# A change to a kernel

A Trainium2 kernel in raw Bass. Each change is traced through the code before it is run; then its result is given, and at the end why.

## The inputs

From the reference program:

~~~python
D_MODEL = 1024
BATCH = 1
SEQ = 512
DEPTH = 2
N_MIXERS = 2
N_A_LAYERS = (DEPTH + 1) // 2
N_B_LAYERS = DEPTH // 2
DIL_CONFIGS = ((128, 1), (512, 4), (2048, 16))
N_GROUPS = len(DIL_CONFIGS)
A_HEADS = 8
A_HEAD_DIM = 128
A_WIDTH = A_HEADS * A_HEAD_DIM
A_QKV_COLS = 3 * N_GROUPS * A_WIDTH
B_HEADS = 8
Q_LORA = 256
KV_LORA = 128
NOPE_DIM = 128
ROPE_DIM = 64
V_DIM = 128
QK_DIM = NOPE_DIM + ROPE_DIM
B_IN_COLS = Q_LORA + KV_LORA + ROPE_DIM
D_FF = 4 * D_MODEL
ROPE_THETA = 10000.0
EPS = 1e-6
Q_BLOCK = 128
NEG_FILL = -1e30
POOL_WINDOWS = (2, 4, 8, 16)
N_POOL_GROUPS = 4
POOL_GROUP_DIM = D_MODEL // 16
POOL_WIDTH = N_POOL_GROUPS * POOL_GROUP_DIM
HEAD_DIM = 64
N_Q_HEADS = D_MODEL // 128
N_KV_HEADS = 2
GROUP = N_Q_HEADS // N_KV_HEADS
Q_WIDTH = N_Q_HEADS * HEAD_DIM
KV_WIDTH = N_KV_HEADS * HEAD_DIM
WINDOW = 128
ROT_DIM = HEAD_DIM // 4
ROPE_THETA_2 = 500000.0
CONV_WIDTH = D_MODEL // 4
CONV_K = 3
N_BRANCHES = 3
FFN_K = 3
ALPHA = (2 * DEPTH) ** 0.25
def setup_inputs(seed=0):
    out = dict(first_inputs(seed))
    for name, value in second_inputs(seed + 1).items():
        if name != "x":
            out[name + "_2"] = value
    return out
def setup_inputs(seed=0):
    import zlib
    import numpy as np
    out = dict(_drawn_inputs(seed))
    spreads = {}
    factors = {'a_q_gain': 6.308,
     'a_k_gain': 5.762,
     'b_q_a_gain': 8.0,
     'b_kv_a_gain': 2.864,
     'b_q_gain': 8.0,
     'b_k_gain': 8.0,
     'pool_scale_2': 2.824,
     'attn_sinks_2': 59.568}
    for name, (base, spread) in spreads.items():
        noise = np.random.default_rng([zlib.crc32(name.encode()), seed]).standard_normal(out[name].shape)
        drawn = base * np.exp(spread * noise) if base else spread * noise
        out[name] = __import__('jax').numpy.asarray(drawn.astype(out[name].dtype))
    for name, factor in factors.items():
        out[name] = (out[name] * factor).astype(out[name].dtype)
    return out
~~~

## The kernel

This version passes the check below. Parts that the changes do not touch are left out, as marked.

~~~python
from contextlib import ExitStack, contextmanager
import numpy as np
import concourse.bass as bass
from concourse import mybir
F32 = mybir.dt.float32
F32R = mybir.dt.float32r
BF16 = mybir.dt.bfloat16
I32 = mybir.dt.int32
ALU = mybir.AluOpType
ACT = mybir.ActivationFunctionType
AX_X = mybir.AxisListType.X
P = 128
S = 512
# ... lines 14 to 30 left out
H_SCALE = 64.0 ** -0.5
# ... lines 32 to 34 left out
C_IDENT, C_ONES, C_MEAN, C_HALF, C_SWAP = (P * n for n in range(5))
# ... lines 36 to 42 left out
L_POOL, L_CONV, L_LN1G, L_LN1B, L_LN2G, L_LN2B, L_SINK = 0, 2, 8, 16, 24, 32, 40
# ... lines 44 to 46 left out
N_LALL = N_LPAR + 2 * P
# ... lines 48 to 53 left out
    for pair in range(1, M_STEPS // M_PER):
        if j == m_round_at(pair) + lag:
            return pair
H_PARTS = ((0, 3), (3, 2), (5, 2), (7, 4))
H_TWIST = {3: 2, 5: 2, 7: 2}
H_STEPS = 16
H_PAIRS = H_STEPS // 2
# ... lines 61 to 67 stand in the diff
H_LAYER = dict(slab=120, group=32 + 2 * len(H_PARTS) + H_SUMS + len(H_GATES) + 1, split=4 + 8 + 8 + 2 * UP_SETS + 8, att=16, hl=1, sq=16, ln=2, ts=2,
               up=UP_SETS - H_SUMS, tw=2 * H_SUMS)
def paired(first):
    return first in H_TWIST and first != H_PARTS[-1][0]
class Pos:
    def __init__(self, n, terms=()):
        self.n, self.terms = n, tuple(terms)
# ... lines 75 to 78 left out
    def times(self, k):
        return Pos(self.n * k, [(per * k, i) for per, i in self.terms])
    def value(self, k=0):
        v = self.n + k
        for per, i in self.terms:
            v = i * per + v
        return v
# ... lines 86 to 91 left out
class Counts:
    NAMES = ("slab", "group", "split", "sq", "qk", "att", "ts", "hl", "ln", "up", "pre", "tw")
    def __init__(self):
        self.at = {name: Pos(0) for name in self.NAMES}
    def take(self, name, k=1):
        at = self.at[name]
        self.at[name] = at + k
        return at
    @contextmanager
    def stage(self, **adds):
        start = dict(self.at)
        yield
        for name in self.NAMES:
            went = self.at[name].n - start[name].n
            assert went in (0, adds.get(name, 0)), (name, went, adds)
            self.at[name] = start[name] + adds.get(name, 0)
    @contextmanager
    def loop(self, eng, runs, adds):
        start = dict(self.at)
        with eng.Fori(0, runs) as i:
            for name in self.NAMES:
                self.at[name] = start[name].inside(adds.get(name, 0), i)
            with self.stage(**adds):
                yield i
        for name in self.NAMES:
            self.at[name] = start[name] + runs * adds.get(name, 0)
# ... lines 118 to 120 left out
            yield i
def staggered(steps, lags, *pieces):
    for j in range(steps + max(lags)):
        for lag, piece in zip(lags, pieces):
# ... lines 125 to 131 stand in the diff
def block_program(nc, n_slabs, x_in, weights, consts, tables, masks_a, swaps_a, gains, table_h, layer_in, posn, out):
    with ExitStack() as ctx:
        def sb(name, shape, dt=F32):
            return ctx.enter_context(nc.sbuf_tensor(name, shape, dt))
        def sem(name):
            return ctx.enter_context(nc.semaphore(name))
# ... lines 138 to 140 left out
        MH = sb("MH", [P, KT, S], F32R)
        ML = sb("ML", [P, KT, S], F32R)
# ... lines 143 to 147 left out
        lpar = sb("lpar", [P, N_LALL])
# ... lines 149 to 155 left out
        def tiles(at, n=1):
            return arena[:, at * S:(at + n) * S]
        def tiles3(at, n):
            return tiles(at, n).rearrange("p (n s) -> p n s", s=S)
        ident, ones = cst[:, C_IDENT:C_IDENT + P], cst[:, C_ONES:C_ONES + P]
# ... lines 161 to 170 left out
        sq_hi, sq_lo = MH[:, 6:8, :], ML[:, 6:8, :]
        rs = tiles3(11, 4)
        rsn = tiles(13)
        sq_first = tiles3(18, 8)
        sq_late = (tiles(8), tiles(9), tiles(10), tiles(14))
        xg, t1, t2 = tiles(15), tiles(16), tiles(17)
        hf = tiles3(15, NHF)
        rs_first = tiles(36)
        warm = tiles(36)
        relu = tiles3(18, 2)
        prob = tuple(tiles(18 + n) for n in range(6)) + tuple(
# ... lines 182 to 209 left out
        x_sum = [tiles(at, 2).rearrange("p (n t) -> p n t", n=4) for at in (40, 5, 7, 9)]
        t_raw = tiles(13, 4).rearrange("p (m j c) -> p m j c", m=4, j=2)
        t_hi, t_lo = (tuple(tiles_r(at + 8 * n, 4).rearrange("p (m j c) -> p m j c", m=4, j=2)
                            for n in range(2)) for at in (18, 22))
        tw_ffn, tw_up = (tiles(at, 3).rearrange("p (n t) -> p n t", t=256) for at in (40, 9))
        tw_out, up_out = tiles3(40, 2), tiles3(9, 2)
        hf2 = tiles3(11, 2)
        cosH, sinH = tiles(0), tiles(1)
        invc = tiles3(2, 2)
        mask_h = arena[:, 4 * S:4 * S + 256]
        posf = tiles(22)
# ... lines 221 to 232 left out
        up_y, up_silu, up_hf = tiles3(5, 2), tiles(7), tiles(8)
        up_raw = [tiles(at, 2).rearrange("p (n t) -> p n t", t=S) for at in (26, 28, 30, 32)]
        rest = arena_r[:, 12 * S:18 * S].rearrange("p (n t) -> p n t", t=S)[:, 0:6:5, :]
        up_sums = [(MH[:, 6:8, :], ML[:, 6:8, :])] + [
            tuple(tiles_r(at, 2).rearrange("p (n t) -> p n t", t=S) for at in pair) for pair in ((34, 36), (38, 40))] + [
            (tiles_r(42, 2).rearrange("p (n t) -> p n t", t=S), rest)]
        XT4 = XT[:, :, :].rearrange("p (n k) s -> p n k s", k=2)
        gx_raw = [tiles(at, 2).rearrange("p (n t) -> p n t", t=256) for at in (24, 26, 28, 30)]
        gx = [(HH[:, 0:KT:2, 256:S], HL[:, 0:KT:2, 256:S])] + [
            tuple(tiles_r(at, 2).rearrange("p (n t) -> p n t", t=256) for at in pair)
            for pair in ((32, 34), (36, 38), (40, 42))]
        g_raw = [tiles(at, 2).rearrange("p (m c) -> p m c", c=256) for at in (20, 22)]
        g_hi, g_lo = ([tiles_r(at, 2).rearrange("p (m c) -> p m c", c=256) for at in pair] for pair in ((28, 24), (30, 26)))
        c_raw = [tiles(at, 2).rearrange("p (m c) -> p m c", c=256) for at in (5, 7)]
        c_hi, c_lo = ([tiles_r(at, 2).rearrange("p (m c) -> p m c", c=256) for at in pair] for pair in ((36, 42), (38, 13)))
        gy_raw = [tiles(at, 2).rearrange("p (n t) -> p n t", t=256) for at in (13, 18, 20, 22)]
        gy = [tuple(x[:, 2 * m:2 * m + 2, :].rearrange("p a (b t) -> p (a b) t", t=256) for x in (MH, ML)) for m in range(4)]
        tw_conv = [tiles(at, 3).rearrange("p (n t) -> p n t", t=256) for at in (18, 20)]
        tw_gate, gate_out = tiles(13, 3).rearrange("p (n t) -> p n t", t=256), tiles3(13, 2)
        CP = 2 + S
        cx = arena[:, 24 * S:24 * S + 2 * CP].rearrange("p (n s) -> p n s", s=CP)
        qh = tiles3(27, 5)
# ... lines 255 to 262 stand in the diff
        t1H, t2H = tiles(40), tiles(41)
        turn1, turn2 = tiles3(9, 2), tiles3(40, 2)
        ps = ctx.enter_context(nc.psum_tensor("ps", [P, 8, S], F32))
        psf = ps[:, :, :].rearrange("p b s -> p (b s)")
# ... lines 267 to 282 left out
        att_s, att_m, att_e, att_n = sem("att_s"), sem("att_m"), sem("att_e"), sem("att_n")
# ... lines 284 to 286 left out
        att_t, att_c, att_o, att_h = sem("att_t"), sem("att_c"), sem("att_o"), sem("att_h")
        lat_taken = sem("lat_taken")
        mp_gained, mp_copied, mp_rope = sem("mp_gained"), sem("mp_copied"), sem("mp_rope")
        mp_turned, kr_gained, kr_turned = sem("mp_turned"), sem("kr_gained"), sem("kr_turned")
        lat_sq, lat_sum, lat_rs = sem("lat_sq"), sem("lat_sum"), sem("lat_rs")
        mp_proj, mp_sq, mp_added, mp_sum = sem("mp_proj"), sem("mp_sq"), sem("mp_added"), sem("mp_sum")
        mp_rs, mp_done, mp_v, mp_free, mp_low = sem("mp_rs"), sem("mp_done"), sem("mp_v"), sem("mp_free"), sem("mp_low")
# ... lines 294 to 300 stand in the diff
        gt_sum, gt_gate = sem("gt_sum"), sem("gt_gate")
        gy_sum, gy_hi, gy_done = sem("gy_sum"), sem("gy_hi"), sem("gy_done")
        gx_sum, gx_hi, gx_done = sem("gx_sum"), sem("gx_hi"), sem("gx_done")
        vt_ready, vt_turned = sem("vt_ready"), sem("vt_turned")
# ... lines 305 to 330 left out
        def h_width(n):
            return P if n == 0 else 2 * P
        def h_steps(pair):
            return [(s, 2 * (pair % 2) + s) for s in range(2)]
        def h_stat(pair, kind):
            at = 20 * (pair % 2) + 4 * H_STATS.index(kind)
            return col[:, at:at + 4]
        def h_turned(g, at, n):
            base = h_bank(g, 6) * S + at
            return psf[:, base:base + n]
        def h_out(g):
            base = h_bank(g, 7) * S
            return psf[:, base:base + 2 * P]
# ... lines 344 to 377 left out
        def wait_set_free(eng, g):
            eng.wait_ge(acc_free[g.mod(2)], g.div(2).times(FREE).value(FREE))
        def wait_taken(eng, g, parts=FREE):
            eng.wait_ge(acc_free[g.mod(2)], g.div(2).times(FREE).value(FREE + parts))
        def wait_used(eng, slab):
            eng.wait_ge(w_used, slab.value(1 + SLOTS))
# ... lines 384 to 427 left out
        def _(act):
# ... lines 429 to 432 left out
            def high_part(s, w=SLAB):
                n = s.mod(SLOTS)
                act.wait_ge(w_load[n], s.div(SLOTS).times(16).value(16))
# ... lines 436 to 458 left out
            def write_high(dst, src, s):
                act.wait_ge(split_src, s.value(1))
                act_f(dst, src, ACT.Copy).then_inc(split_hi, 1)
            def first_norm(gain):
# ... lines 463 to 471 left out
                def first_high(slab):
                    act.wait_ge(w_load[slab], 16)
                    act.wait_ge(w_used, slab + 1)
                    act_f(wh[:, slab, :], raw[:, slab, :], ACT.Copy).then_inc(w_hi, 1)
# ... lines 476 to 496 left out
                act_f(ones_r[:, :], ones, ACT.Copy).then_inc(ones_ready, 1)
# ... lines 498 to 554 left out
            def a_copies(g, tset, first):
                for t in (first, first + 1):
                    act_f(qk[:, 4 * tset + t, :], bank(g, t), ACT.Copy).then_inc(qk_kept, 1)
# ... lines 558 to 575 left out
            def a_next(g, n, q):
                here, s = c.take("group"), c.take("slab", 4)
# ... lines 578 to 592 left out
            def a_turned(pair, g, unit):
                act.wait_ge(ap_t, 8 * pair + unit + 1)
                act_f(pT[:, unit % 2, :], bank(g, unit % 2), ACT.Copy).then_inc(ap_c, 1)
            def a_high(pair, g, hd):
                act.wait_ge(ap_o, 2 * pair + hd + 1)
                act_f(MH[:, 2 * pair + hd, :], a_out(g, hd), ACT.Copy).then_inc(ap_h, 1)
            def a_finish(pair, g):
                here, s = c.take("group"), c.take("slab", 4)
# ... lines 601 to 613 left out
            def a_pair(pair, before, second):
# ... lines 615 to 626 left out
                act_f(vA[:, :, :], ps[:, 4 * g.mod(2):4 * g.mod(2) + 4, :], ACT.Copy).then_inc(acc_free[g.mod(2)], FREE)
# ... lines 628 to 636 left out
                act_f(vB[0:64, 1:5, :], src[64:P], ACT.Copy).then_inc(ap_v, 1)
                high_parts(s + (SLOTS + 1), 1)
                return g
            def twist_high(k):
                act.wait_ge(raw_taken, raw_read(TWIST_UNITS[k]))
                act_f(t_hi[k % 2], t_raw, ACT.Copy).then_inc(tw_hi, 1)
            def twist_copy(k, g, tw):
                act.wait_ge(tw_first, k + 1)
                act_f(tw[:, 5], tw_bank(g, 0)[:, 0], ACT.Copy).then_inc(tw_copied, 1)
            def twist_square(k, i, sp):
# ... lines 647 to 651 left out
                act_f(MH[:, 2 * i:2 * i + 2, :], tw_out, ACT.Square).then_inc(split_hi, 2)
            def scaled_highs(last_up, layer):
# ... lines 654 to 656 left out
                act_f(HH[:, 1:KT:2, 256:S], XS[:, 1:KT:2, 256:S], ACT.Copy).then_inc(xs_hi, 1)
            def sum_high(n, layer):
# ... lines 659 to 663 left out
                act_f(dst, x_sum[n], ACT.Copy).then_inc(xs_hi, 1)
            def ffn(between, layer):
                s0, k0 = c.at["slab"], c.take("tw", 12).n
                def first_quarter():
                    for half in range(2):
                        g, last = set_of(4, *((enter_scale, 3) if half == 0 else ()))
                        s = c.take("split", 4)
                        for t in range(4):
# ... lines 672 to 677 left out
                            act_f(MH[:, 4 * half + t, :], relu[:, t % 2, :], ACT.Square).then_inc(split_hi, 1)
# ... lines 679 to 714 left out
            before = None
            for pair in range(A_HEADS // 2):
                with c.stage(**A_PAIR):
                    before = a_pair(pair, before, second)
# ... lines 719 to 755 left out
            def m_key_high(b, pair, h):
                act_f(k_hi[pair % 2][h], ps[:, b, :], ACT.Copy).then_inc(mn_hi, 1)
# ... lines 758 to 835 left out
            def m_copy(j):
                act.wait_ge(att_t, (a + j).value(1))
                act_f(pTM[:, j % 2, :], ps[:, 2, :], ACT.Copy).then_inc(att_c, 1)
            def m_exp(j):
                act.wait_ge(att_m, (a + j).value(1))
                act_f(smM[j % 3], smM[j % 3], ACT.Exp, scale=q_scale(j), bias=col[:, 2 + j % 2:3 + j % 2],
                      accum_out=col[:, 4 + j % 2:5 + j % 2]).then_inc(att_e, 1)
            def m_high(j):
                act.wait_ge(att_o, (a + j).value(1))
                act_f(MH[:, j // 4, (j % 4) * P:(j % 4 + 1) * P], m_out(j), ACT.Copy).then_inc(att_h, 1)
# ... lines 846 to 861 left out
            def copy_high(s, first, g):
                for t in range(4):
                    wait_taken(act, g, t + 1)
                    act_f(HH[:, first + t, :], XT[:, first + t, :], ACT.Copy).then_inc(split_hi, 1)
# ... lines 866 to 872 left out
            def closing(nslab, beta, end=False):
# ... lines 874 to 898 left out
                if end:
                    act_f(t2H, bank(gl, 1), ACT.Copy, scale=-1.0).then_inc(off_ready, 1)
                for k, at in enumerate(HALVES):
                    act.wait_ge(ln_var, ln.times(2).value(k + 1))
# ... lines 903 to 925 left out
            def up_sum_highs(n):
                for m in range(4):
                    act.wait_ge(up_sum, n + m + 1)
                    act_f(up_sums[m][0], up_raw[m], ACT.Copy).then_inc(up_hi, 1)
            def gate_high(u):
# ... lines 931 to 934 left out
                act_f(t_hi_u, t_raw_u, ACT.Copy).then_inc(gt_hi, 1)
            def gate_sum_high(layer, m):
                act.wait_ge(gx_sum, 4 * layer + m + 1)
                act_f(gx[m][0], gx_raw[m], ACT.Copy).then_inc(gx_hi, 1)
            def set_slab():
                high_parts(c.take("slab") + SLOTS, 1)
            def gate_twisted(k, before):
                g, s, u = c.take("group", 2), c.take("slab", 4), 2 * k
                for i in range(2):
# ... lines 944 to 947 left out
                    act_f(tw_gate[:, 5], tw_bank(g + i, 0)[:, 0], ACT.Copy).then_inc(gt_copied, 1)
# ... lines 949 to 951 left out
                    if i == 0:
                        wait_taken(act, before)
# ... lines 954 to 1037 left out
            for layer in turns(c, DEPTH2, H_LAYER):
                hl = c.take("hl")
                g, last = set_of(4, done=2 if layer else 0)
                act.wait_ge(h_ready, hl.value(1))
                act.dma_start(lpar[:, :], layer_in[layer]).then_inc(layer_load, 16)
                wait_used(act, last)
                for dst, t in ((u[:, 0, 16:UP], 0), (u[:, 1, 16:UP], 1), (xc[:, 0, :], 2), (xc[:, 1, :], 3)):
                    act_f(dst, bank(g, t), ACT.Copy).then_inc(acc_free[g.mod(2)], 1)
                for m in range(4):
                    act.wait_ge(gy_sum, 4 * layer + m + 1)
                    act_f(gy[m][0], gy_raw[m], ACT.Copy).then_inc(gy_hi, 1)
                g, last = set_of(2)
                wait_used(act, last)
                act_f(qh[:, 4, :], bank(g, 0), ACT.Copy).then_inc(acc_free[g.mod(2)], 1)
                act_f(vtH, bank(g, 1), ACT.Copy).then_inc(vt_ready, 1)
                gkv = g
                def values_out():
                    act.wait_ge(vt_turned, hl.value(1))
                    vps = bank(gkv, 2).rearrange("p (t s) -> p t s", s=P)
                    act_f(vzH[:, 0, :, 0:64], vps[:, :, 0:64], ACT.Copy).then_inc(acc_free[gkv.mod(2)], 1)
                    act_f(vzH[:, 1, :, 64:P], vps[:, :, 64:P], ACT.Copy).then_inc(acc_free[gkv.mod(2)], 2)
# ... lines 1059 to 1065 left out
                for t in range(4):
                    act_f(qh[:, t, :], bank(g, t), ACT.Copy).then_inc(acc_free[g.mod(2)], 1)
                high_parts(s + 7, 1)
                g, s = c.take("group", 2), c.take("slab", 4)
                for i in range(2):
# ... lines 1071 to 1074 left out
                    act_f(tw_conv[i][:, 5], tw_bank(g + i, 0)[:, 0], ACT.Copy).then_inc(gt_copied, 1)
# ... lines 1076 to 1078 left out
                gate, s = c.take("group"), c.take("slab", 4)
                g = c.take("group")
                act.wait_ge(layer_load, hl.times(16).value(16))
                for t in range(2):
                    act.wait_ge(mix_done, hl.times(2).value(t + 1))
                    act_f(pooled[:, t, :], bank(g, t), ACT.Identity, scale=lpar[:, L_POOL + t:L_POOL + t + 1])\
# ... lines 1085 to 1087 left out
                for t in range(2):
                    act_f(MH[:, t, :], pooled[:, t, :], ACT.Copy).then_inc(split_hi, 1)
                log_and_exp()
                def gate_slab(n, low, half):
                    n, at = (s + (SLOTS + n)).mod(SLOTS), slice(512 * half, 512 * half + 512)
                    if not low:
                        act_f(wh[:, n, at], raw[:, n, at], ACT.Copy)
# ... lines 1095 to 1098 left out
                a = c.take("att", H_STEPS)
                def exps(pair, s, n):
                    if s == 0:
                        act.wait_ge(att_m, (a + 2 * pair).value(2))
                        act_f(h_stat(pair, "sink"), h_stat(pair, "gap"), ACT.Exp)
# ... lines 1104 to 1110 stand in the diff
                def turned(j):
                    w = 2 * P if j % 4 == 0 else 4 * P
                    act.wait_ge(att_t, (a + j).value(1))
                    act_f(pTH[:, j % 2, 0:w], h_turned(gate, 0, w), ACT.Copy).then_inc(att_c, 1)
# ... lines 1115 to 1153 stand in the diff
                    act_f(sg[:, t, :], sg[:, t, :], ACT.Sigmoid).then_inc(gate_ready, 1)
                merged = c.at["split"]
                for half in range(2):
                    for b, k in enumerate((1, 2, 1)):
                        if half or b:
                            before = c.at["group"] + (-1)
                            if (half, b) in H_GATES:
                                gate_twisted(10 * layer + 2 + 2 * H_GATES.index((half, b)), before)
                            else:
# ... lines 1163 to 1167 left out
                                wait_taken(act, before)
# ... lines 1169 to 1189 left out
        def _(pe):
            c = Counts()
            mm = nc.tensor.matmul
            def wait_low(s):
                slot, turns = s.mod(SLOTS), s.div(SLOTS)
                if slot >= FIRST_LOW:
                    pe.wait_ge(w_lo[slot], turns.times(16).value(16))
                elif turns.terms or turns.n:
                    pe.wait_ge(w_lo[slot], turns.times(16).value(0))
# ... lines 1199 to 1217 left out
            def features(nslab, xh, xl, ready, first=0, n_tiles=4, width=512, per_slab=2, between=None, at=1, inside=None,
                         high_ready=None, each_bank=False):
                n_k = nslab * per_slab
                def body(g, slot, k, kt):
# ... lines 1222 to 1247 left out
                    for t in range(n_tiles):
                        if each_bank and kt == 0:
                            pe.wait_ge(acc_free[g.mod(2)], g.div(2).times(FREE).value(t + 1))
# ... lines 1251 to 1456 left out
            before = None
            for pair in range(A_HEADS // 2):
                with c.stage(**A_PAIR):
                    if pair:
                        before = a_pair(pair, nothing, nothing, None, before)
                    else:
                        before = a_pair(pair, split_ready(s1), split_ready(s2), first_norm, before)
            def heads_ready(kt):
                if kt >= 6:
                    wait_taken(pe, before, 2 * (kt - 5))
# ... lines 1467 to 1559 left out
            def m_transpose(j):
                if j > 0:
                    pe.wait_ge(att_c, (a + j).value(0))
                pe.wait_ge(att_n, (a + j).value(1))
# ... lines 1564 to 1566 left out
            def m_output(j):
# ... lines 1568 to 1570 left out
                pe.wait_ge(att_c, (a + j).value(1))
# ... lines 1572 to 1616 left out
            def closing(nslab, xh, xl, end=False):
# ... lines 1618 to 1656 left out
                for k, b in enumerate((2, 0)):
                    pe.wait_ge(ln_sum, ln.times(2).value(k + 1))
                    mm(bank(gl, b)[:, HALVES[k]], mean_w, sq8[KT - 1][:, HALVES[k]], start=True, stop=True)\
                        .then_inc(ln_ms, 1)
                if end:
# ... lines 1662 to 1665 left out
                    for dst in kept:
                        mm(dst, ident, t2H, start=False, stop=True).then_inc(centred, 1)
# ... lines 1668 to 1715 left out
            for layer in turns(c, DEPTH2, H_LAYER):
                hl = c.take("hl")
# ... lines 1718 to 1720 left out
                def turn_values(g):
                    pe.wait_ge(vt_ready, hl.value(1))
                    for t in range(4):
                        op = nc.tensor.transpose(bank(g, 2)[:, t * P:(t + 1) * P], vtH[:, t * P:(t + 1) * P], ident)
# ... lines 1725 to 1730 left out
                gate, s = c.take("group"), c.take("slab", 4)
                a = c.take("att", H_STEPS)
                def gate_tiles(first, n):
                    for i in range(first, first + n):
# ... lines 1735 to 1738 left out
                        for w, x in ((wh, HH), (wh, HL), (wl, HH)):
                            op = mm(bank(gate, t), w[:, slot, at:at + P], x[:, kt, :],
                                    start=(kt == 0 and w is wh and x is HH), stop=(kt == KT - 1 and w is wl))
# ... lines 1742 to 1744 left out
                def mix():
                    g = c.take("group")
                    wait_set_free(pe, g)
                    pe.wait_ge(layer_load, hl.times(16).value(16))
                    for t in range(2):
                        pe.wait_ge(pool_ready, hl.times(2).value(t + 1))
                        mm(bank(g, t), lpar[:, L_MIX + t * P:L_MIX + (t + 1) * P], pooled[:, t, :], start=True, stop=True)\
                            .then_inc(mix_done, 1)
                def scores(pair):
                    t = pair // 2
                    if pair == 0:
                        pe.wait_ge(qh_done, hl.times(5).value(5))
                        pe.wait_ge(mix_taken, hl.times(2).value(2))
                    else:
                        pe.wait_ge(att_m, (a + 2 * pair).value(0))
                    for s, n in h_steps(pair):
                        keys = slice(max(n - 1, 0) * P, (n + 1) * P)
                        for h in range(2):
                            rows = slice(64 * h, 64 * h + 64)
                            op = mm(h_scores(gate, s, h, h_width(n)), qh[rows, t, n * P:(n + 1) * P], kH[rows, keys],
                                    start=True, stop=True)
                    op.then_inc(att_s, 2)
                def transpose(j):
                    if j > 0:
# ... lines 1769 to 1781 stand in the diff
                                at, cols = (h * per + k) * P, slice(64 * h, 64 * h + 64)
                                op = mm(h_out(gate)[cols, s * P:(s + 1) * P], vzH[:, h, n - per + 1 + k, cols],
                                        pTH[:, s, at:at + P], start=(k == 0), stop=(k == per - 1))
                    op.then_inc(att_o, 2)
                wait_set_free(pe, gate)
# ... lines 1787 to 1804 stand in the diff
                branches = ((1, 0, split_ready(s4)), (2, 2, nothing), (1, 6, split_ready(s4 + 2)))
                for half in range(2):
                    for b, (k, at, ready) in enumerate(branches):
                        if (half, b) in H_GATES:
# ... lines 1809 to 1815 left out
                        features(k, MH, ML, ready, first=at, each_bank=not half and not b)
# ... lines 1817 to 1822 left out
                closing(sets, MH, ML, layer == DEPTH2 - 1)
        @block.vector
        def _(dve):
# ... lines 1826 to 2049 left out
            def twist_raw(k, s):
                n = s.mod(SLOTS)
                for m in range(2):
                    dve.wait_ge(w_load[n + m], s.div(SLOTS).times(16).value(16))
# ... lines 2054 to 2065 left out
            def gate_raw(u, s):
                n, (t, _, _) = s.mod(SLOTS), unit(u)
                dve.wait_ge(w_load[n], s.div(SLOTS).times(16).value(16))
# ... lines 2069 to 2127 left out
            def twist_hidden(i, sp):
                dve.wait_ge(split_hi, sp.value(2 * i + 2))
                at = slice(2 * i, 2 * i + 2)
                v.tensor_tensor(ML[:, at, :], hf2, MH[:, at, :], ALU.subtract).then_inc(split_done, 2)
# ... lines 2132 to 2157 left out
            def ffn(after_first, layer):
# ... lines 2159 to 2171 left out
                def first_quarter():
                    for half in range(2):
# ... lines 2174 to 2180 left out
                        for t in range(5):
# ... lines 2182 to 2189 left out
                            if t >= 1:
                                dve.wait_ge(split_hi, (s + t).value(0))
                                v.tensor_tensor(ML[:, 4 * half + t - 1, :], hf[:, (t - 1) % NHF, :],
                                                MH[:, 4 * half + t - 1, :], ALU.subtract).then_inc(split_done, 1)
# ... lines 2194 to 2235 left out
            def normed(t, tile):
                dve.wait_ge(lat_rs, 1 + t // 2)
                return v.scalar_tensor_tensor(out=tile, in0=lat[:, t, :], scalar=par[:, gains3[t]:gains3[t] + 1],
                                              in1=rs[:, t // 2, :], op0=ALU.mult, op1=ALU.mult)
# ... lines 2240 to 2338 left out
            def m_top(j):
# ... lines 2340 to 2349 left out
                v.tensor_scalar(col[:, 2 + j % 2:3 + j % 2], col[:, j % 2:j % 2 + 1], q_scale(j), -1.0, ALU.mult, ALU.mult)\
                    .then_inc(att_m, 1)
            m_bottom = normalise_row(S, smM)
            def m_normalise(j):
                dve.wait_ge(att_e, (a + j).value(1))
                m_bottom(j).then_inc(att_n, 1)
            def m_low(j):
                dve.wait_ge(att_h, (a + j).value(1))
                at = slice((j % 4) * P, (j % 4 + 1) * P)
                v.tensor_tensor(ML[:, j // 4, at], m_out(j), MH[:, j // 4, at], ALU.subtract).then_inc(mp_low, 1)
# ... lines 2360 to 2400 left out
            def closing(nslab, scale, gamma, beta, end=False):
# ... lines 2402 to 2426 left out
                for t in range(4, KT):
                    if t == KT - 1:
                        break
                    dve.wait_ge(ln_tile, ln.times(3).value(t - 3))
# ... lines 2431 to 2461 left out
                def variance(k, b):
                    at = HALVES[k]
                    dve.wait_ge(ln_ms, ln.times(2).value(k + 1))
# ... lines 2465 to 2508 left out
            def up_twisted(first, sets, more):
                k, s, sp = c.take("tw", 2 * sets).n, c.at["slab"], c.take("split", 2 * sets)
                def low_part(i):
                    dve.wait_ge(split_hi, (sp + i).value(1))
                    v.tensor_tensor(ML[:, i, :], up_hf, MH[:, i, :], ALU.subtract).then_inc(split_done, 1)
# ... lines 2514 to 2549 left out
            def up_part(first, sets):
# ... lines 2551 to 2563 left out
                for k in range(n_twist, sets):
# ... lines 2565 to 2570 left out
                    for w in (1, 0):
                        for t in range(4):
                            if w:
                                dve.wait_ge(y_ready, n.times(4).value(t + 1))
# ... lines 2575 to 2580 left out
                    def make(t, tile):
                        dve.wait_ge(silu_ready, n.times(2).value(t + 1))
# ... lines 2583 to 2592 left out
            for layer in turns(c, DEPTH2, H_LAYER):
                hl, hl_slab = c.take("hl"), c.at["slab"]
# ... lines 2595 to 2617 left out
                def turned(tiles, taken):
                    n = len(tiles)
                    x = qh[:, tiles[0]:tiles[0] + n, :]
                    cos, sin = (table.unsqueeze(1).broadcast_to((P, n, S)) for table in (cosH, sinH))
                    wait_taken(dve, *taken)
                    v.stream_shuffle(turn2[:, 0:n, :], x, HALF_TURN)
                    v.tensor_tensor(turn1[:, 0:n, :], x, cos, ALU.mult)
                    dve.drain()
                    v.tensor_tensor(turn2[:, 0:n, :], turn2[:, 0:n, :], sin, ALU.mult)
                    dve.drain()
# ... lines 2628 to 2631 left out
                def rope_queries(t, n):
                    turned(range(t, t + n), (gq, t + n))
# ... lines 2634 to 2652 left out
                gate, _ = skip_set(4)
                c.take("group")
                wait_taken(dve, g0)
                dve.wait_ge(layer_load, hl.times(16).value(16))
# ... lines 2657 to 2659 left out
                for w in (2, 1, 0):
                    for t in range(2):
                        tap = lpar[:, L_CONV + 2 * w + t:L_CONV + 2 * w + t + 1]
# ... lines 2663 to 2670 left out
                def mixed_lows():
                    for t in range(2):
                        dve.wait_ge(split_hi, (p + t).value(1))
                        v.tensor_tensor(ML[:, t, :], pooled[:, t, :], MH[:, t, :], ALU.subtract).then_inc(split_done, 1)
                def gated():
                    for t in range(2):
                        v.tensor_tensor(hfH[:, t, :], gb[:, t, :], cy[:, t, :], ALU.mult).then_inc(split_src, 1)
                def gated_lows():
# ... lines 2679 to 2685 stand in the diff
                    held(dve, dve_held)
# ... lines 2687 to 2736 stand in the diff
                        v.tensor_tensor(HL[:, t, :], mg[:, t, :], HH[:, t, :], ALU.subtract).then_inc(split_done, 1)
                gate_input_sums(gx_raw, gx_sum)
                merged, u0 = c.at["split"], UNITS * layer + 4
                for half in range(2):
                    for b, k in enumerate((1, 2, 1)):
# ... lines 2742 to 2760 left out
                        else:
                            dve.wait_ge(gate_ready, hl.times(4).value(4))
# ... lines 2763 to 2815 left out
    for pair in range(A_HEADS // 2):
# ... lines 2817 to 2832 left out
    for pair in range(B_HEADS // 2):
# ... lines 2834 to 2940 left out
        for at, name in ((L_LN1G, "ln1_g_2"), (L_LN1B, "ln1_b_2"), (L_LN2G, "ln2_g_2"), (L_LN2B, "ln2_b_2")):
# ... lines 2942 to 2974 left out
~~~

## The check

Each version is built for the chip and then run in the instruction-level simulator with its race detector on. The run must end, and the outputs must be finite and agree with the reference within bounds. A version can fail by a data race, a semaphore race, a deadlock, NaN or inf, wrong values, a read of memory that it has not written, or a refusal by the build. The simulator fills memory that was never written with NaN and refuses most reads of bytes that still belong to an earlier tile.

## Change 1, to the kernel above

~~~diff
--- before.py
+++ after.py
@@ -61,7 +61,7 @@
 H_STATS = ("most", "less", "sum", "sink", "gap")
 HALVES = (slice(0, 256), slice(256, 512))
 HALF_TURN = [i + 8 if i < 8 else i - 8 if i < 16 else i for i in range(32)]
-GATE_LEAD = 10
+GATE_LEAD = 9
 END_ORDER = (0, 1, 2, 4, 5, 6, 7, 3)
 H_SUMS = sum(H_TWIST.values())
 H_GATES = ((0, 2), (1, 0), (1, 1), (1, 2))
@@ -125,7 +125,9 @@
             if 0 <= j - lag < steps:
                 piece(j - lag)
 def gate_tiles_at(pair):
-    return (4, 0, 0) if pair == 0 else (3, 0, 0) if pair == 1 else (1, 1, 0) if pair < H_PAIRS else (1, 1, 1)
+    ends = {0: (3, 0, 0), 1: (4, 0, 0), 2: (0, 2, 1), 3: (0, 1, 1), H_PAIRS: (0, 1, 2), H_PAIRS + 1: (0, 1, 1),
+            H_PAIRS + 2: (2, 0, 0)}
+    return ends.get(pair, (0, 1, 0))
 def add_waits(eng, sem, pos, k=0):
     if pos.terms or pos.n + k > 0:
         eng.wait_ge(sem, pos.value(k))
@@ -255,8 +257,7 @@
         kH = tiles(32)
         vzH = tiles(34, 2).rearrange("p (h t s) -> p h t s", h=2, s=P)
         vtH = tiles(36)
-        smH = tuple(tiles(at) for at in (36, 37, 38, 15))
-        out_raw = tiles(41)
+        smH = tuple(tiles(at) for at in (36, 37, 38, 15, 42, 43))
         pTH = tiles3(39, 2)
         rsH, dsq = tiles(37), tiles(38)
         sq8 = tuple(tiles(at) for at in (20, 21, 22, 23, 21, 13, 14, 15))
@@ -294,7 +295,6 @@
         mn_hi, mn_low = sem("mn_hi"), sem("mn_low")
         ang_ready, trig_ready = sem("ang_ready"), sem("trig_ready")
         pool_ready, mix_done, mix_taken = sem("pool_ready"), sem("mix_done"), sem("mix_taken")
-        low_done = sem("low_done")
         qh_done = sem("qh_done")
         gate_ready, att_out = sem("gate_ready"), sem("att_out")
         gt_hi, gt_low, gt_first, gt_copied = sem("gt_hi"), sem("gt_low"), sem("gt_first"), sem("gt_copied")
@@ -1104,7 +1104,7 @@
                     w = h_width(n)
                     for h in range(2):
                         at = slice(2 * s + h, 2 * s + h + 1)
-                        p = smH[(2 * pair + s) % 4][:, h * w:(h + 1) * w]
+                        p = smH[(2 * pair + s) % 6][:, h * w:(h + 1) * w]
                         op = act_f(p, p, ACT.Exp, scale=H_SCALE, bias=h_stat(pair, "less")[:, at],
                                    accum_out=h_stat(pair, "sum")[:, at])
                     op.then_inc(att_e, 1)
@@ -1115,39 +1115,37 @@
                 def high(pair):
                     act.wait_ge(att_o, (a + 2 * pair).value(2))
                     at = slice(2 * (pair % 2) * P, 2 * (pair % 2) * P + 2 * P)
-                    if pair >= 2:
-                        act.wait_ge(low_done, hl.times(H_STEPS).value(2 * pair - 2))
-                    act_f(out_raw[:, at], h_out(gate), ACT.Copy).then_inc(att_out, 2)
-                    act.drain()
-                    act_f(MH[:, 2 + pair // 2, at], out_raw[:, at], ACT.Copy).then_inc(att_h, 2)
+                    act_f(MH[:, 2 + pair // 2, at], h_out(gate), ACT.Copy).then_inc(att_h, 2)
                 def raw_gates(first):
                     for t in (first, first + 1):
                         act_f(sg[:, t, :], bank(gate, t), ACT.Copy).then_inc(acc_free[gate.mod(2)], 1)
-                for pair in range(H_PAIRS + 2):
-                    if pair >= 2:
-                        high(pair - 2)
-                    for k, n in h_steps(pair):
-                        if pair < H_PAIRS:
-                            exps(pair, k, n)
-                        if 1 <= pair <= H_PAIRS:
-                            turned(2 * pair - 2 + k)
-                    if pair == H_PAIRS:
-                        wait_used(act, s + 3)
-                        raw_gates(0)
-                        raw_gates(2)
-                    if pair == 0:
+                for pair in range(1, H_PAIRS + 3):
+                    if pair <= H_PAIRS:
+                        exps(pair - 1, *h_steps(pair - 1)[0])
+                    if pair >= 3:
+                        high(pair - 3)
+                    if 2 <= pair < H_PAIRS + 2:
+                        turned(2 * pair - 4)
+                    if pair <= H_PAIRS:
+                        exps(pair - 1, *h_steps(pair - 1)[1])
+                    if 2 <= pair < H_PAIRS + 2:
+                        turned(2 * pair - 3)
+                    if pair == 1:
                         high_part(s + SLOTS)
                         less_high_part(s + SLOTS)
-                    if pair == 1:
+                    if pair == H_PAIRS + 1:
                         for t in range(2):
                             write_high(MH[:, 6 + t, :], hfH[:, t, :], p + (2 + t))
-                    for n, at in ((1, 2), (2, 6)):
+                    for n, at in ((1, 4), (2, 8)):
                         if pair == at:
                             act.wait_ge(w_load[(s + (SLOTS + n)).mod(SLOTS)], (s + (SLOTS + n)).div(SLOTS).times(16).value(16))
                             act.wait_ge(w_used, (s + (SLOTS + n)).value(1))
                         if at <= pair < at + 2:
                             for half in range(2):
                                 gate_slab(n, pair > at, half)
+                wait_used(act, s + 3)
+                raw_gates(0)
+                raw_gates(2)
                 high_parts(s + (SLOTS + 3), 1)
                 act.drain()
                 for t in range(4):
@@ -1769,13 +1767,13 @@
                         pe.wait_ge(att_c, (a + j).value(0))
                     pe.wait_ge(att_n, (a + j).value(1))
                     for b in range(2 if j % 4 == 0 else 4):
-                        op = nc.tensor.transpose(h_turned(gate, b * P, P), smH[j % 4][:, b * P:(b + 1) * P], ident)
+                        op = nc.tensor.transpose(h_turned(gate, b * P, P), smH[j % 6][:, b * P:(b + 1) * P], ident)
                     op.then_inc(att_t, 1)
                 def outputs(pair):
-                    pe.wait_ge(att_c, (a + 2 * pair).value(2))
                     if pair > 0:
                         pe.wait_ge(att_out, hl.times(H_STEPS).value(2 * pair))
                     for s, n in h_steps(pair):
+                        pe.wait_ge(att_c, (a + 2 * pair).value(s + 1))
                         per = h_width(n) // P
                         for k in range(per):
                             for h in range(2):
@@ -1787,18 +1785,18 @@
                 gate_tiles(0, 6)
                 mix()
                 done = gate_tiles(6, GATE_LEAD - 6)
-                for pair in range(H_PAIRS + 2):
-                    tiles_at = gate_tiles_at(pair) if pair <= H_PAIRS else (0, 0, 0)
+                for pair in range(H_PAIRS + 3):
+                    tiles_at = gate_tiles_at(pair)
                     if pair < H_PAIRS:
                         scores(pair)
-                    if pair >= 2:
-                        outputs(pair - 2)
+                    if pair >= 3:
+                        outputs(pair - 3)
                     done = gate_tiles(done, tiles_at[0])
-                    if 1 <= pair <= H_PAIRS:
-                        transpose(2 * pair - 2)
+                    if 2 <= pair < H_PAIRS + 2:
+                        transpose(2 * pair - 4)
                     done = gate_tiles(done, tiles_at[1])
-                    if 1 <= pair <= H_PAIRS:
-                        transpose(2 * pair - 1)
+                    if 2 <= pair < H_PAIRS + 2:
+                        transpose(2 * pair - 3)
                     done = gate_tiles(done, tiles_at[2])
                 assert done == 32
                 s4 = c.take("split", 4)
@@ -2679,7 +2677,7 @@
                     for t in range(2):
                         dve.wait_ge(split_hi, (p + (2 + t)).value(1))
                         v.tensor_tensor(ML[:, 6 + t, :], hfH[:, t, :], MH[:, 6 + t, :], ALU.subtract).then_inc(split_done, 1)
-                beside = {0: (mixed_lows, gated), 1: (gated_lows,)}
+                beside = {0: (mixed_lows,), H_PAIRS: (gated,)}
                 a = c.take("att", H_STEPS)
                 def most(pair):
                     dve.wait_ge(att_s, (a + 2 * pair).value(2))
@@ -2687,50 +2685,50 @@
                     for k, n in h_steps(pair):
                         w = h_width(n)
                         for h in range(2):
-                            v.tensor_tensor_reduce(out=smH[(2 * pair + k) % 4][:, h * w:(h + 1) * w],
+                            v.tensor_tensor_reduce(out=smH[(2 * pair + k) % 6][:, h * w:(h + 1) * w],
                                                    in0=h_scores(gate, k, h, w), in1=mask_h[:, 256 - w:256], scale=1.0,
                                                    scalar=NEG, op0=ALU.add, op1=ALU.max,
                                                    accum_out=h_stat(pair, "most")[:, 2 * k + h:2 * k + h + 1])
-                def stats(here, before):
-                    if here is not None:
-                        at = L_SINK + 2 * (here // 2)
-                        sink = lpar[:, at:at + 2].unsqueeze(1).broadcast_to((P, 2, 2))
-                        mx, gap = (h_stat(here, kind).rearrange("p (s h) -> p s h", h=2) for kind in ("most", "gap"))
-                    if before is not None:
-                        den = h_stat(before, "sum")
-                        dve.wait_ge(att_e, (a + 2 * before).value(2))
-                        v.tensor_tensor(den, den, h_stat(before, "sink"), ALU.add)
+                def stats(pair):
+                    at = L_SINK + 2 * (pair // 2)
+                    sink = lpar[:, at:at + 2].unsqueeze(1).broadcast_to((P, 2, 2))
+                    mx, gap = (h_stat(pair, kind).rearrange("p (s h) -> p s h", h=2) for kind in ("most", "gap"))
                     dve.drain()
-                    if here is not None:
-                        v.scalar_tensor_tensor(out=mx, in0=mx, scalar=H_SCALE, in1=sink, op0=ALU.mult, op1=ALU.max)
-                    if before is not None:
-                        v.reciprocal(den, den)
+                    v.scalar_tensor_tensor(out=mx, in0=mx, scalar=H_SCALE, in1=sink, op0=ALU.mult, op1=ALU.max)
                     dve.drain()
-                    if here is not None:
-                        v.tensor_tensor(gap, sink, mx, ALU.subtract)
-                        v.tensor_scalar(h_stat(here, "less"), h_stat(here, "most"), -1.0, None, ALU.mult).then_inc(att_m, 2)
-                    if before is not None:
-                        for k, n in h_steps(before):
-                            w = h_width(n)
-                            for h in range(2):
-                                p = smH[(2 * before + k) % 4][:, h * w:(h + 1) * w]
-                                op = v.tensor_scalar(p, p, den[:, 2 * k + h:2 * k + h + 1], None, ALU.mult)
-                            op.then_inc(att_n, 1)
+                    v.tensor_tensor(gap, sink, mx, ALU.subtract)
+                    v.tensor_scalar(h_stat(pair, "less"), h_stat(pair, "most"), -1.0, None, ALU.mult).then_inc(att_m, 2)
+                def normed(pair):
+                    den = h_stat(pair, "sum")
+                    dve.wait_ge(att_e, (a + 2 * pair).value(2))
+                    v.tensor_tensor(den, den, h_stat(pair, "sink"), ALU.add)
+                    dve.drain()
+                    v.reciprocal(den, den)
+                    dve.drain()
+                    for k, n in h_steps(pair):
+                        w = h_width(n)
+                        for h in range(2):
+                            p = smH[(2 * pair + k) % 6][:, h * w:(h + 1) * w]
+                            op = v.tensor_scalar(p, p, den[:, 2 * k + h:2 * k + h + 1], None, ALU.mult)
+                        op.then_inc(att_n, 1)
                 def low_parts(pair):
                     dve.wait_ge(att_h, (a + 2 * pair).value(2))
                     at = slice(2 * (pair % 2) * P, 2 * (pair % 2) * P + 2 * P)
                     t = 2 + pair // 2
-                    v.tensor_tensor(ML[:, t, at], out_raw[:, at], MH[:, t, at], ALU.subtract).then_inc(low_done, 2)
-                for pair in range(H_PAIRS + 2):
+                    v.tensor_tensor(ML[:, t, at], h_out(gate), MH[:, t, at], ALU.subtract).then_inc(att_out, 2)
+                for pair in range(H_PAIRS + 3):
+                    if 2 <= pair < H_PAIRS + 2:
+                        normed(pair - 2)
                     if pair < H_PAIRS:
                         most(pair)
-                    if pair <= H_PAIRS:
-                        stats(pair if pair < H_PAIRS else None, pair - 1 if pair else None)
+                        stats(pair)
                     for work in beside.get(pair, ()):
                         work()
-                    if pair >= 2:
-                        low_parts(pair - 2)
+                    if pair >= 3:
+                        low_parts(pair - 3)
+                dve.drain()
                 dve.sem_inc(acc_free[1 - gate.mod(2)], FREE)
+                gated_lows()
                 def merged_low(s, first):
                     for t in range(first, first + 4):
                         dve.wait_ge(split_hi, (s + t).value(1))
~~~

### Trace

1. The hunks in order.
   - `GATE_LEAD` goes from 10 to 9.
   - `gate_tiles_at` is a new table over pairs 0 to 10.
   - `smH` gains arena tiles 42 and 43, and `out_raw` (tile 41) goes.
   - The semaphore `low_done` goes.
   - ACT: `exps` indexes `% 6`; `high` copies `h_out(gate)` straight into `MH`; the loop runs over 1..10; slab work and `write_high` move; `raw_gates` follows the loop.
   - PE: `transpose` indexes `% 6`; `outputs` waits `att_c` per step; the loop has 11 trips, with transposes two and outputs three pairs behind scores.
   - DVE: `beside` moves `gated`; `stats` splits into `stats` and `normed`; `low_parts` reads `h_out` and increments `att_out`; a drain precedes the `acc_free` increment, and `gated_lows` follows it.

2. Gate tiles: does `assert done == 32` hold? `H_PAIRS` = 8. The lead is 9; pairs 0 to 3 add 3, 4, 3 and 2, making 21; pairs 4 to 7 add 1 each, making 25; pairs 8, 9 and 10 add 3, 2 and 2, making 32. It holds.

3. Is there a cycle among the engines? First trips, with `a` taken as 0:
   - DVE trip 0 needs `att_s` 2 and raises `att_m` to 2. ACT trip 1 runs `exps(0)` and raises `att_e` to 2.
   - DVE trip 1 raises `att_m` to 4. PE trip 2 issues `scores(2)` on `att_m` 4, then `transpose(0)` on `att_n` 1. DVE trip 2 opens with `normed(0)` on `att_e` 2, already supplied.
   - PE trip 3: `scores(3)` needs `att_m` 6 from DVE trip 2; `outputs(0)` needs `att_c` 1 and 2 from ACT trip 2.
   - ACT trip 3: `exps(2)` first needs `att_m` 6, then `high(0)` needs `att_o` 2. DVE trip 3 ends in `low_parts(0)` on `att_h` 2, then PE trip 4 runs `outputs(1)` on `att_out` 2.
   Every edge points to an earlier or same-trip action that comes before the waiter.

4. The last trips. DVE trip 8 does `normed(6)` on `att_e` 14 (ACT trip 7), then `gated`, then `low_parts(5)`. PE trip 8 transposes 12 and 13; ACT trip 8 copies them; PE trip 9 runs `outputs(6)`. DVE trip 9 does `normed(7)` on `att_e` 16 (ACT trip 8), which frees transposes 14 and 15 in PE trip 9. PE trip 10 runs `outputs(7)` on `att_out` 14 from DVE trip 9, then two gate tiles. ACT trip 10 takes `high(7)`, DVE trip 10 takes `low_parts(7)`. No cycle; each count reaches 16.

5. Can `most(pair)` overwrite an `smH` slot still being transposed? Pair 3 uses slots 0 and 1, last used by pair 0. Transposes 0 and 1 issue in PE trip 2, and `scores(3)` in trip 3. `most(3)` waits `att_s` 8 from `scores(3)`. The Trainium skill's TensorE page says matmuls start and complete in program order, so both transposes are finished. Pair 7 against pair 4 repeats it.

6. Are the statistics columns, two deep, still safe? DVE trip 2 runs `normed(0)` before `most(2)` on the same columns. Its `att_e` 2 wait shows ACT has finished with `less` and `gap`, and has written `sum` and `sink`. ACT writes pair 2's `sum` only after `att_m` 6, which follows the leading `dve.drain()` in `stats(2)` and so the reads of `den`. Inside `normed`, a drain separates the add, the reciprocal and the scale. The writes of `most` are also drained before use.

7. `pTH` has two halves. ACT trip 4 does `high(1)` before `turned(4)`; `high(1)` waits `att_o` 4, so `outputs(1)` has read half 0. The same wait covers `turned(5)` and half 1. In the turned bank, `transpose(j)` waits for copy j-1. Closed by that ordering.

8. The output bank: can ACT, DVE and PE meet there? ACT reads after `att_o`. DVE waits `att_h`, raised by that ACT copy, and then reads. PE's `outputs(pair)` waits `att_out` 2*pair, raised by that DVE read. The three accesses are serial, as bank collision demands. `att_out` has one incrementer, DVE, adding 16 per layer, which matches `hl.times(H_STEPS)`. The per-step `att_c` wait precedes the first read of each half.

9. Legality: `tensor_tensor(ML..., h_out(gate), MH..., subtract)` has one PSUM input and one SBUF input, within the limit of one PSUM tensor input on the PSUM page. ACT's copy from PSUM into `MH` is also legal.

10. Tiles 42 and 43: who else owns them? `c_hi[1]` is `tiles_r(42, 2)`, read by the convolution matmuls issued before `scores`; the first new write, `most(2)`, waits `att_s`. `gx[3]`'s low half is also 42 and 43, written after the loop; slots 4 and 5 were last transposed for pair 5, and `low_parts(7)` puts DVE behind those. `up_sums` 42 belongs to the up-projection. Within the 44 tiles already addressed, no bounds problem. The placements of `gb`, `cy`, `hfH` and `sg` are left out, so an alias there cannot be excluded.

11. `gated` moves to DVE trip 8. ACT trip 9's `write_high` waits `split_src`, and `gated_lows` waits `split_hi` after the loop. The third branch uses `split_ready(s4 + 2)`, so `MH` and `ML` rows 6 and 7 are covered. One residual: `raw_gates` writes `sg` while `gated_lows` may still read `hfH`, which matters only if they share tiles, an unseen fact.

12. The middle branch has `nothing` as its ready check for rows 2 to 5. The gate projection that PE issues just before its products takes the other bank set, freed by `dve.sem_inc(acc_free[1 - gate.mod(2)], FREE)`. The new `dve.drain()` puts all `low_parts` before it, and each of those followed its `high`.

13. Slab replacement: assuming eight gate tiles per slab (the index lines are left out), slab 1 ends at tile 16 in PE trip 1, and ACT replaces it at trip 4; slab 2 ends at tile 24 in trip 6, replaced at trip 8; the last ends in trip 10, and ACT waits `wait_used(act, s + 3)` after the loop. The waits on `w_load` and `w_used` are kept. That last wait also puts later ACT writes into `HH` after the gate reads.

14. Removed names: every printed use of `out_raw` and `low_done` is gone. ACT's removed `low_done` wait guarded `out_raw` only, which no longer exists.

15. Weighing: no printed line shows a fault. The riskiest new access is DVE reading `h_out(gate)` in PSUM, closed by `pe.wait_ge(att_out, hl.times(H_STEPS).value(2 * pair))`. What remains is a possible race from unseen tile aliases under longer-lived `gb`, `cy` and `hfH`. The forecast is a pass.

Verdict before the run: it passes the check (chance of passing: 77 in 100).

### Result

The version passed the check. It also gave the right result on a Trainium2 chip.

## Why change 1 passed

A near version failed with a data race:

~~~text
PsumBankConflict: PSUM bank conflict (core 0): PE WRITE(ps) and the earlier DVE READ(ps) both use PSUM bank 3, partitions 0-31, and nothing orders them: the earlier instruction is DVE instruction #1542 and engine PE is only synchronized with DVE instructions through #1541.
Prior Instruction I-24888 : DVE TensorTensor out=[dt.float32r@ML_set+2816:[[4096, 128], [1, 256]]] in=[dt.float32@ps_set+1536:[[4096, 128], [1, 256]], dt.float32r@MH_set+2816:[[4096, 128], [1, 256]]] op=AluOpType.subtract  update:S[att_out]+=2
[cut]
~~~

From that version to this one:

~~~diff
--- before.py
+++ after.py
@@ -2727,4 +2727,5 @@
                     if pair >= 3:
                         low_parts(pair - 3)
+                dve.drain()
                 dve.sem_inc(acc_free[1 - gate.mod(2)], FREE)
                 gated_lows()
~~~

The easiest place to break was the handover of the PSUM set at the end of the attention loop. `low_parts` now reads `h_out(gate)` in PSUM, and the last one, for pair 7, is followed by `dve.sem_inc(acc_free[1 - gate.mod(2)], FREE)`, which lets PE fill the other set. No wait on `att_out` covers that last read, since `outputs` waits only for earlier pairs.

The rule is from the Trainium skill's PSUM page: a stand-alone increment does not by itself signal completion of its engine's earlier work, whereas one behind a drain does. `dve.drain()` supplies that.

The near version lacks only this line. Its message names the DVE subtract reading `ps_set+1536` (bank 3) into `ML_set+2816`. As 2816 = 5*512 + 256, that is tile 5, second half: `low_parts(7)`. PE was synchronized only through #1541, one short of #1542. Bank 3 is in the released set, so the PE write is likely the next group in that set; the part of the message shown does not print its instruction.

In the kernel before the change `low_parts` read `out_raw` in SBUF. ACT's PSUM copy was complete by `att_h`, which DVE waited for, so the same increment was safe.

The trace in hindsight. The forecast was right. Step 12 decided it, naming the `dve.drain()` ahead of the release, though for the readiness of rows 2 to 5 and not for the PSUM read. Step 15 is false: it says the `h_out(gate)` read is "closed by" the `att_out` wait. That wait reaches at most 14 within the layer, for `outputs(7)`, so it leaves the read by `low_parts(7)` open; the drain closes it. Step 8 has the same gap: it calls the accesses to the output bank serial on that wait, which holds between pairs but not for the last read against the next PE write. The other counts recompute correctly: 32 gate tiles, and 16 increments per layer. Step 13 assumed eight tiles per slab, and steps 10 and 11 left tile aliases open because their lines are left out; the simulator pass found no race there, and the chip run gave the right result.

To carry over. When a change makes an engine's last work before a stand-alone `sem_inc` a PSUM read, check that a drain, or an increment on that read which the next writer waits for, orders it before the bank set is reused. Follow the last trip separately, because a wait that guards each next trip does not cover it.
